# A change to a kernel

A Trainium2 kernel in Tile. Each change is traced through the code before it is run; then its result is given, and at the end why.

## The inputs

From the reference program:

~~~python
D_MODEL = 1024
BATCH = 1
SEQ = 256
DEPTH = 1
MIX_WIDTH = D_MODEL
HEAD_DIM = 64
ATTN_WIDTH = MIX_WIDTH // 2
GMLP_WIDTH = MIX_WIDTH - ATTN_WIDTH
N_ATTN_HEADS = ATTN_WIDTH // HEAD_DIM
N_GMLP_HEADS = GMLP_WIDTH // HEAD_DIM
GMLP_HEAD_DIM = GMLP_WIDTH // N_GMLP_HEADS
IN_PROJ_WIDTH = 3 * ATTN_WIDTH + 2 * GMLP_WIDTH
MOBA_BLOCK = 256
MOBA_TOPK = 3
Q_CHUNK = 32
GMLP_CHUNK = 128
D_FF = 2816
ROPE_THETA = 10000.0
NORM_EPS = 1e-6
N_MOD = 9
NEG_INF = -1e30
_first_inputs = first_inputs
_narrow_inputs = first_inputs
DEPTH_2 = 2
GRID_W = 64
CTX_LEN = 256
RMS_EPS = 1e-6
GN_EPS = 1e-6
NA_HEADS = 8
NA_HEAD_DIM = 64
NA_WIDTH = NA_HEADS * NA_HEAD_DIM
WIN_R = 8
WIN_C = 16
HY_WIDTH = D_MODEL - NA_WIDTH
HY_BANDS = 8
HY_EMB = 1 + 2 * HY_BANDS
HY_ORDER = 64
HY_TARGET = 1e-2
HY_FAST_PCT = 0.3
HY_SLOW_PCT = 1.5
EVEN_IN = 3 * NA_WIDTH + 3 * HY_WIDTH
EVEN_CAT = NA_WIDTH + HY_WIDTH
RET_HEADS = 4
RET_KEY_DIM = D_MODEL // RET_HEADS
RET_VAL_DIM = 2 * RET_KEY_DIM
def setup_inputs(seed=0):
    out = dict(first_inputs(seed))
    for name, value in second_inputs(seed + 1).items():
        if name != "x":
            out[name + "_2"] = value
    return out
def setup_inputs(seed=0):
    import zlib
    import numpy as np
    out = dict(_drawn_inputs(seed))
    spreads = {}
    factors = {'gmlp_ln_g': 3.032,
     'gmlp_ln_b': 2.913,
     'ctx_2': 24.954,
     'c_ctx_2': 15.047,
     'b_mod_2': 8.0,
     'norm_gain_2': 8.0,
     'na_q_gain_2': 64.0,
     'na_k_gain_2': 64.0,
     'na_rpb_2': 64.0,
     'hy_conv_b_2': 8.0,
     'hy_fw1_2': 8.0,
     'hy_fb1_2': 8.0,
     'hy_fw2_2': 7.957,
     'hy_fb2_2': 8.0,
     'hy_fw3_2': 7.97,
     'hy_fb3_2': 8.0,
     'hy_fw4_2': 7.992,
     'hy_freq_2': 8.0,
     'ret_logit_f_2': 43.832,
     'ret_logit_b_2': 43.352,
     'ret_in_2': 6.721,
     'ret_out_2': 6.771}
    for name, (base, spread) in spreads.items():
        noise = np.random.default_rng([zlib.crc32(name.encode()), seed]).standard_normal(out[name].shape)
        drawn = base * np.exp(spread * noise) if base else spread * noise
        out[name] = jnp.asarray(drawn.astype(out[name].dtype))
    for name, factor in factors.items():
        out[name] = (out[name] * factor).astype(out[name].dtype)
    return out
~~~

## The kernel

This version passes the check below. Parts that the changes do not touch are left out, as marked.

~~~python
import math
from contextlib import ExitStack
import numpy as np
import concourse.bass as bass
import concourse.tile as tile
from concourse import mybir
from concourse.masks import make_identity
F32 = mybir.dt.float32
F32R = mybir.dt.float32r
I32 = mybir.dt.int32
AF = mybir.ActivationFunctionType
OP = mybir.AluOpType
AX = mybir.AxisListType.X
P = 128
T = 256
D = 1024
ND = 8
FF = 2816
NF = 22
GROUPS = ((0, 8), (8, 16), (16, 22))
EPS = 1e-6
NEG = -1e30
VECS = (
# ... lines 24 to 30 left out
VOFF = {}
# ... lines 32 to 35 left out
NV = _o
PI_PARTS = []
# ... lines 38 to 44 left out
def _sin_coefs():
    x = np.cos(np.pi * (np.arange(400) + 0.5) / 400) * (math.pi / 2 * 1.01)
    s = x * x
    y = (np.sin(x) / x - 1.0) / s
    return [float(c) for c in np.polynomial.polynomial.polyfit(s, y, 5)]
SIN_C = _sin_coefs()
def trace(tc, A, dbg=None):
    nc = tc.nc
    es = ExitStack()
    vec = nc.vector
    act = nc.scalar
    pe = nc.tensor
    def pool(name, bufs=1, psum=False, stack=es):
        kw = {"space": bass.MemoryType.PSUM} if psum else {}
        return stack.enter_context(tc.tile_pool(name=name, bufs=bufs, **kw))
    def tl(pl, shape, dt, tag, bufs=None):
        kw = {} if bufs is None else {"bufs": bufs}
        return pl.tile(shape, dt, name=tag, tag=tag, **kw)
    def f32(ap):
        return ap.bitcast(F32)
    def dump(name, ap):
        if dbg is not None and name in dbg:
            nc.sync.dma_start(dbg[name], ap)
# ... lines 68 to 70 left out
    tpool = pool("tmp", 3)
    ps_mm = pool("psmm", 6, psum=True)
    ps_sm = pool("pssm", 2, psum=True)
    def bank(shape=None):
        return tl(ps_mm, shape or [P, 512], F32, "mm")
    def sbank(shape=None):
        return tl(ps_sm, shape or [P, 512], F32, "sm")
    vecs = tl(const, [P, NV], F32, "vecs")
    nc.scalar.dma_start(vecs, A["vecs"])
    def V(name, i=0, n=1):
        o, w = VOFF[name]
        return vecs[:, o + i:o + i + n]
# ... lines 83 to 87 left out
    yH = tl(const, [P, ND, 2 * T], F32R, "yH")
    yL = tl(const, [P, ND, 2 * T], F32R, "yL")
    def load_w(src, n):
        raw = tl(wpool, [P, 1024], F32, "wraw", 3)
        nc.sync.dma_start(raw[:, :n], src)
        H = tl(wpool, [P, 1024], F32R, "wH", 3)
        act.copy(H[:, :n], raw[:, :n])
        L = tl(wpool, [P, 1024], F32R, "wL", 3)
        vec.tensor_tensor(L[:, :n], raw[:, :n], f32(H[:, :n]), op=OP.subtract)
        return H, L
    def mm3(ps, aH, aL, bH, bL, start, stop):
        pe.matmul(ps, aH, bH, start=start, stop=False)
        pe.matmul(ps, aH, bL, start=False, stop=False)
        pe.matmul(ps, aL, bH, start=False, stop=stop)
    def split(H, L, x, copy=None):
        (copy or act.copy)(H, x)
        vec.tensor_tensor(L, x, f32(H), op=OP.subtract)
    def rsqrt(x, n, out=None):
        y = out if out is not None else tl(spool, [P, n], F32, f"rs_y{n}")
        t = tl(spool, [P, n], F32, f"rs_t{n}")
        xh = tl(spool, [P, n], F32, f"rs_x{n}")
        vec.tensor_scalar(y.bitcast(I32), x.bitcast(I32), -0.5, float(0x5F3759DF), op0=OP.mult, op1=OP.add)
        vec.tensor_scalar(xh, x, -0.5, None, op0=OP.mult)
        for _ in range(3):
            vec.tensor_tensor(t, y, y, op=OP.mult)
            vec.tensor_tensor(t, t, xh, op=OP.mult)
            vec.scalar_tensor_tensor(y, t, 1.5, y, op0=OP.add, op1=OP.mult)
        return y
    def mean_rsqrt(ps, n, count):
        x = tl(spool, [P, n], F32, f"mr_x{n}")
        vec.tensor_scalar(x, ps, 1.0 / count, EPS, op0=OP.mult, op1=OP.add)
        return rsqrt(x, n)
    mstack = ExitStack()
    mpool = pool("mods", stack=mstack)
    mod = {}
    modA = {}
    crow = {}
    for key in ("1", "l0", "c0", "l1", "c1"):
        mod[key] = tl(const, [P, 72], F32, f"mod_{key}")
        modA[key] = tl(const, [P, 24], F32, f"moda_{key}")
    def row_of(name):
        if name not in crow:
            t = tl(mpool, [P, D], F32, "crow", 2)
            src = A[name]
            nc.sync.dma_start(t, bass.AP(tensor=src.tensor, offset=src.offset, ap=[[0, P], [1, D]]))
            act.activation(t, t, AF.Silu)
            crow[name] = t
        return crow[name]
    units = []
    for ch in range(9):
        for j in range(8):
            units.append(("wada", ch, j, (("1", "c"),)))
    for ch in range(9):
        for j in range(8):
            units.append(("wmod0", ch, j, (("l0", "c_2"), ("c0", "c_ctx_2"))))
    for ch in range(9):
        for j in range(8):
            st = (("l1", "c_2"), ("c1", "c_ctx_2")) if ch < 5 else (("l1", "c_2"),)
            units.append(("wmod1", ch, j, st))
    gains = {"1": [("norm_ffn1", 0), ("norm_mix", 0), ("norm_ffn2", 0)]}
    for i in range(2):
        for k in ("l", "c"):
            gains[f"{k}{i}"] = [("norm_gain", (i * 3 + q) * 8) for q in range(3)]
    bias_of = {"1": "b_ada", "l0": "b_mod0", "c0": "b_mod0", "l1": "b_mod1", "c1": "b_mod1"}
    upos = [0]
    def pump(k):
        for _ in range(k):
            if upos[0] >= len(units):
                return
            src, ch, j, streams = units[upos[0]]
            upos[0] += 1
            raw = tl(mpool, [P, D], F32, "mraw", 3)
            nc.sync.dma_start(raw, A[src][ch * 8 + j])
            for key, c in streams:
                junk = tl(mpool, [P, D], F32, "mjunk", 1)
                vec.scalar_tensor_tensor(junk, raw, 1.0, row_of(c), op0=OP.mult, op1=OP.mult,
                                         accum_out=mod[key][:, ch * 8 + j:ch * 8 + j + 1])
            if j == 7:
                for key, c in streams:
                    m = mod[key][:, ch * 8:ch * 8 + 8]
                    vec.tensor_tensor(m, m, V(bias_of[key], ch * 8, 8), op=OP.add)
                    if ch in (1, 4, 7):
                        gn, go = gains[key][ch // 3]
                        vec.scalar_tensor_tensor(modA[key][:, ch // 3 * 8:ch // 3 * 8 + 8], m, 1.0,
                                                 V(gn, go, 8), op0=OP.add, op1=OP.mult)
                    if ch in (2, 8):
                        vec.tensor_scalar(m, m, 0.5, None, op0=OP.mult)
    def need(key, ch):
        base = {"1": 0, "l0": 72, "c0": 72, "l1": 144, "c1": 144}[key]
        n = base + ch * 8 + 8 - upos[0]
        if n > 0:
            pump(n)
    class Norm:
        def __init__(self, seg):
            self.sl = slice(seg * T, seg * T + T)
            self.acc = None
        def add(self, d):
            x = r[:, d, self.sl]
            if d == 0:
                self.acc = tl(tpool, [P, T], F32, "sqacc", 3)
                act.activation(self.acc, x, AF.Square)
                return
            sq = tl(tpool, [P, T], F32, "sq", 4)
            act.activation(sq, x, AF.Square)
            if d < ND - 1:
                vec.tensor_tensor(self.acc, self.acc, sq, op=OP.add)
            else:
                self.last = sq
        def finish(self):
            ps = sbank([P, 2])
            for tt in range(2):
                c = slice(tt * P, tt * P + P)
                pe.matmul(ps[:, tt:tt + 1], self.acc[:, c], ones1, start=True, stop=False)
                pe.matmul(ps[:, tt:tt + 1], self.last[:, c], ones1, start=False, stop=True)
            rs = mean_rsqrt(ps, 2, D)
            pb = sbank([P, T])
            for tt in range(2):
                pe.matmul(pb[:, tt * P:tt * P + P], rs[:, tt:tt + 1].to_broadcast([P, P]), ident,
                          start=True, stop=True)
            self.rb = pb
        def modulate(self, key, which):
            ch = which * 3
            need(key, ch + 1)
            for d in range(ND):
                a = modA[key][:, which * 8 + d:which * 8 + d + 1]
                sh = mod[key][:, ch * 8 + d:ch * 8 + d + 1]
                hn = tl(tpool, [P, T], F32, "hn", 3)
                vec.tensor_tensor(hn, r[:, d, self.sl], self.rb, op=OP.mult)
                act.activation(yH[:, d, self.sl], hn, AF.Identity, scale=a, bias=sh)
                yf = tl(tpool, [P, T], F32, "yf", 3)
                vec.tensor_scalar(yf, hn, a, sh, op0=OP.mult, op1=OP.add)
                vec.tensor_tensor(yL[:, d, self.sl], yf, f32(yH[:, d, self.sl]), op=OP.subtract)
    def norm_of(seg):
        n = Norm(seg)
        for d in range(ND):
            n.add(d)
        n.finish()
        return n
    def resid_add(ps, d, segs, keys, ch, norms):
        for s in segs:
            sl = slice(s * T, s * T + T)
            g = mod[keys[s]][:, ch * 8 + d:ch * 8 + d + 1]
            o = ps[:, sl] if len(segs) == 2 else ps[:, :T]
            vec.scalar_tensor_tensor(r[:, d, sl], o, g, r[:, d, sl], op0=OP.mult, op1=OP.add)
            if norms is not None:
                norms[s].add(d)
    def ffn(w_gu, w_dn, keys, gate_ch, segs, rate, norms):
        N = T * len(segs)
        joint = len(segs) == 2
        with ExitStack() as st:
            hp = pool("ffn_h", stack=st)
            nslot = 12 if joint else 24
            def up(f):
                pump(rate)
                gH, gL = load_w(A[w_gu][f], D)
                uH, uL = load_w(A[w_gu][NF + f], D)
                if joint:
                    pg = bank()
                    pu = bank()
                else:
                    pb = bank()
                    pg = pb[:, :T]
                    pu = pb[:, T:]
                for ps, H, L in ((pg, gH, gL), (pu, uH, uL)):
                    for k in range(ND):
                        w = slice(k * P, k * P + P)
                        mm3(ps, H[:, w], L[:, w], yH[:, k, :N], yL[:, k, :N], k == 0, k == ND - 1)
                sg = tl(tpool, [P, 512], F32, "sg", 2)
                act.activation(sg[:, :N], pg, AF.Silu)
                h = tl(tpool, [P, 512], F32, "hf", 2)
                vec.tensor_tensor(h[:, :N], sg[:, :N], pu, op=OP.mult)
                hH = tl(hp, [P, N], F32R, "hH", nslot)
                hL = tl(hp, [P, N], F32R, "hL", nslot)
                split(hH, hL, h[:, :N])
                return hH, hL
            def down(ps, d, k0, k1, hs, start, stop):
                H, L = load_w(A[w_dn][d][:, k0 * P:k1 * P], (k1 - k0) * P)
                for k in range(k0, k1):
                    w = slice((k - k0) * P, (k - k0) * P + P)
                    mm3(ps, H[:, w], L[:, w], hs[k][0], hs[k][1], start and k == k0, stop and k == k1 - 1)
            hs = {}
            if joint:
                for gi, (k0, k1) in enumerate(GROUPS):
                    for f in range(k0, k1):
                        hs[f] = up(f)
                    for key in keys:
                        need(key, gate_ch)
                    last = gi == len(GROUPS) - 1
                    for d in range(ND):
                        pump(rate)
                        ps = bank()
                        down(ps, d, k0, k1, hs, True, True)
                        resid_add(ps, d, segs, keys, gate_ch, norms if last else None)
            else:
                for f in range(NF):
                    hs[f] = up(f)
                need(keys[segs[0]], gate_ch)
                for d in range(ND):
                    pump(rate)
                    ps = bank([P, T])
                    for gi, (k0, k1) in enumerate(GROUPS):
                        down(ps, d, k0, k1, hs, gi == 0, gi == len(GROUPS) - 1)
                    resid_add(ps, d, segs, keys, gate_ch, norms)
    def out_proj(w, nk, H_of, L_of, N, segs, keys, ch, norms):
        for s in segs:
            need(keys[s], ch)
        for d in range(ND):
            ps = bank([P, N])
            for k0 in range(0, nk, 8):
                H, L = load_w(A[w][d][:, k0 * P:(k0 + 8) * P], D)
                for k in range(k0, k0 + 8):
                    c = slice((k - k0) * P, (k - k0) * P + P)
                    mm3(ps, H[:, c], L[:, c], H_of(k), L_of(k), k == 0, k == nk - 1)
            resid_add(ps, d, segs, keys, ch, norms)
    def proj_tm(w, n, tiles):
        out = [bank() for _ in tiles]
        for kk in range(4):
            H, L = load_w(A[w][n, kk], D)
            for j in range(2):
                k = 2 * kk + j
                c = slice(j * 512, j * 512 + 512)
                for ps, t in zip(out, tiles):
                    tk = slice(t * P, t * P + P)
                    mm3(ps, yH[:, k, tk], yL[:, k, tk], H[:, c], L[:, c], k == 0, k == ND - 1)
        return out
    def proj_fm(ps, w, n, sl):
        H, L = load_w(A[w][n], D)
        for k in range(ND):
            c = slice(k * P, k * P + P)
            mm3(ps, H[:, c], L[:, c], yH[:, k, sl], yL[:, k, sl], k == 0, k == ND - 1)
    def transpose4(src, out_copy, n=4):
        pt = bank()
        for j in range(n):
            pe.transpose(pt[:, j * P:j * P + P], src(j), ident)
        out_copy(pt[:, :n * P].rearrange("p (n q) -> p n q", n=n))
    fpool_stack = ExitStack()
    specp = pool("spec", stack=fpool_stack)
    specA = tl(specp, [P, 2, 512], F32, "specA")
    specB = tl(specp, [P, 2, 512], F32, "specB")
    specC = tl(specp, [P, 512], F32, "specC")
    def filter_spectrum():
        with ExitStack() as st:
            fp = pool("filt", stack=st)
            fwd = tl(fp, [P, 2, 512], F32, "dft_f")
            nc.sync.dma_start(fwd, A["dft_f"])
# ... lines 333 to 341 left out
            MAGIC = 12582912.0
            for li in range(3):
                K = 32 if li == 0 else 64
# ... lines 345 to 398 left out
            vec.tensor_scalar(m1, V("mask0"), -1.0, 1.0, op0=OP.mult, op1=OP.add)
            vec.tensor_scalar(specC, specA[:, 0, :], V("mask0"), None, op0=OP.mult)
            vec.scalar_tensor_tensor(specC, ps, m1, specC, op0=OP.mult, op1=OP.add)
        dump("d_specA", specA)
        dump("d_specB", specB)
    nc.scalar.dma_start(r[:, :, :T], A["xT"])
    pump(16)
    n0 = norm_of(0)
    n0.modulate("1", 0)
    nc.gpsimd.dma_start(r[:, :, T:], A["ctxT"])
    nm = [Norm(0)]
    ffn("w1_gu", "w1_dn", ["1"], 2, [0], 1, nm)
    dump("d_h1", r[:, :, :T])
    filter_spectrum()
    nm[0].finish()
    nm[0].modulate("1", 1)
    with ExitStack() as st:
        mp = pool("mix1", stack=st)
        wk = pool("mix1w", 3, stack=st)
        cs = tl(mp, [P, 2, 2, 32], F32, "rope")
        nc.gpsimd.dma_start(cs, A["rope1"])
        mask = tl(mp, [P, T], F32, "cmask")
        nc.gpsimd.dma_start(mask, A["cmask"])
# ... lines 422 to 429 left out
        for qi in range(2):
            pump(3)
            out = proj_tm("w_in", qi, (0, 1))
            dstT = tl(mp, [P, 4, T], F32, f"qkT{qi}")
            for tt in range(2):
                pv = out[tt].rearrange("p (h s e) -> p h s e", h=8, s=2)
                x1, x2 = pv[:, :, 0, :], pv[:, :, 1, :]
                c = cs[:, tt, 0, :].rearrange("p (o e) -> p o e", o=1).to_broadcast([P, 8, 32])
                s = cs[:, tt, 1, :].rearrange("p (o e) -> p o e", o=1).to_broadcast([P, 8, 32])
                rot = tl(wk, [P, 8, 2, 32], F32, "rot", 2)
                ta = tl(wk, [P, 8, 32], F32, "rota", 2)
                tb = tl(wk, [P, 8, 32], F32, "rotb", 2)
                vec.tensor_tensor(ta, x1, c, op=OP.mult)
                vec.tensor_tensor(tb, x2, s, op=OP.mult)
                vec.tensor_tensor(rot[:, :, 0, :], ta, tb, op=OP.subtract)
                ta = tl(wk, [P, 8, 32], F32, "rota", 2)
                tb = tl(wk, [P, 8, 32], F32, "rotb", 2)
                vec.tensor_tensor(ta, x2, c, op=OP.mult)
                vec.tensor_tensor(tb, x1, s, op=OP.mult)
                vec.tensor_tensor(rot[:, :, 1, :], ta, tb, op=OP.add)
                rf = rot.rearrange("p h s e -> p (h s e)")
                tk = slice(tt * P, tt * P + P)
# ... lines 452 to 456 left out
        for tt in range(2):
            t = tl(mp, [P, 512], F32, f"v1_{tt}")
            act.copy(t, out[tt])
            vt.append(t)
        def att1(qt):
            nk = (qt + 1) * P
            po = bank()
            rsum = tl(spool, [P, 8], F32, "sm_sum8")
            for h in range(8):
                rows = slice((h % 2) * 64, (h % 2) * 64 + 64)
                ps = bank([P, T])
                pe.matmul(ps[:, :nk], qT[rows, h // 2, qt * P:qt * P + P], kT[rows, h // 2, :nk],
                          start=True, stop=True)
                s = tl(wk, [P, T], F32, "a1s")
                vec.scalar_tensor_tensor(s[:, :nk], ps[:, :nk], 0.125, mask[:, T - nk:], op0=OP.mult, op1=OP.add)
                nmx = tl(spool, [P, 1], F32, "nmx")
                vec.tensor_reduce(nmx, s[:, :nk], AX, OP.max, negate=True)
                act.activation(s[:, :nk], s[:, :nk], AF.Exp, bias=nmx, accum_out=rsum[:, h:h + 1])
                pT = tl(wk, [P, 2, P], F32, "a1pT", 2)
                transpose4(lambda j: s[:, j * P:j * P + P], lambda pt: act.copy(pT[:, :qt + 1, :], pt), qt + 1)
                for kt in range(qt + 1):
                    pe.matmul(po[:, h * 64:h * 64 + 64], pT[:, kt, :], vt[kt][:, h * 64:h * 64 + 64],
                              start=kt == 0, stop=kt == qt)
            rin = tl(spool, [P, 8], F32, "sm_rin8")
            vec.reciprocal(rin, rsum)
            o = tl(mp, [P, 512], F32, "at1", 2)
            vec.tensor_tensor(o.rearrange("p (h e) -> p h e", h=8), po.rearrange("p (h e) -> p h e", h=8),
                              rin.rearrange("p (h o) -> p h o", o=1).to_broadcast([P, 8, 64]), op=OP.mult)
            return o
        def rms_rows(x, row):
            sq = tl(tpool, [P, 512], F32, "sg", 2)
            ss = tl(spool, [P, 1], F32, "rmss")
            act.activation(sq, x, AF.Square, accum_out=ss)
            rs = mean_rsqrt(ss, 1, 512)
            vec.scalar_tensor_tensor(x, x, rs, lnb[:, row, :], op0=OP.mult, op1=OP.mult)
# ... lines 492 to 499 left out
        for tt in range(2):
            t = tl(mp, [P, 512], F32, f"g1_{tt}")
            act.activation(t, gv[tt], AF.Gelu_apprx_tanh)
            gt.append(t)
        merged = []
        ats = [att1(qt) for qt in range(2)]
        for tt in range(2):
            pump(3)
            t = gt[tt]
            st6 = tl(spool, [P, 6], F32, "bn6")
# ... lines 510 to 528 left out
        for tt in range(2):
            rms_rows(ats[tt], 2)
            tk = slice(tt * P, tt * P + P)
            for half, x in ((0, ats[tt]), (1, merged[tt])):
                transpose4(lambda j: x[:, j * P:j * P + P],
                           lambda pt: split(yH[:, half * 4:half * 4 + 4, tk], yL[:, half * 4:half * 4 + 4, tk], pt))
        pump(6)
        nm = [Norm(0)]
        out_proj("w_out", 8, lambda k: yH[:, k, :T], lambda k: yL[:, k, :T], T, [0], ["1"], 5, nm)
    dump("d_h2", r[:, :, :T])
    nm[0].finish()
    nm[0].modulate("1", 2)
    nm = [Norm(0)]
    ffn("w2_gu", "w2_dn", ["1"], 8, [0], 1, nm)
    dump("d_h3r", r[:, :, :T])
    nm[0].finish()
    for d in range(ND):
        vec.scalar_tensor_tensor(r[:, d, :T], r[:, d, :T], V("norm_final", d), nm[0].rb, op0=OP.mult, op1=OP.mult)
    dump("d_x1", r[:, :, :T])
    kk0 = ["l0", "c0"]
    nC = norm_of(1)
    nC.modulate("c0", 0)
    nL = norm_of(0)
    nL.modulate("l0", 0)
    nm = [Norm(0), Norm(1)]
    ffn("fa0_gu", "fa0_dn", kk0, 2, [0, 1], 1, nm)
    dump("d_a0", r)
    nm[0].finish()
    nm[0].modulate("l0", 1)
    nm[1].finish()
    nm[1].modulate("c0", 1)
    with ExitStack() as st:
        mp = pool("mix2", stack=st)
        hyx0 = tl(mp, [P, 4, 512], F32, "hyx0")
        hyz = tl(mp, [P, 4, 512], F32, "hyz")
        with ExitStack() as st2:
            ap_ = pool("att2", stack=st2)
            wk = pool("att2w", 2, stack=st2)
            qkT = [tl(ap_, [P, 4, 512], F32, f"qk2T{i}") for i in range(2)]
# ... lines 568 to 596 left out
            def att2(qt, hb, po):
                lat = qt < 2
                for h in range(hb * 4, hb * 4 + 4):
                    rows = slice((h % 2) * 64, (h % 2) * 64 + 64)
                    qs = qT[rows, h // 2, qt * P:qt * P + P]
                    s = tl(wk, [P, 512], F32, "a2s", 3)
                    if lat:
                        ps = bank()
                        pe.matmul(ps, qs, kT[rows, h // 2, :], start=True, stop=True)
                        bt = tl(tpool, [P, T], F32, "hn", 3)
                        nc.sync.dma_start(bt, A["nabias"][h, qt])
                        vec.scalar_tensor_tensor(s[:, :T], ps[:, :T], 0.125, bt, op0=OP.mult, op1=OP.add)
                        act.activation(s[:, T:], ps[:, T:], AF.Copy, scale=0.125)
                        nk, kts = 512, (0, 1, 2, 3)
                    else:
                        ps = bank([P, T])
                        pe.matmul(ps, qs, kT[rows, h // 2, T:], start=True, stop=True)
# ... lines 614 to 629 left out
            def conv(n, dst):
                pump(1)
                ps = bank()
                proj_fm(ps, "even_hy", n, slice(0, 512))
                act.activation(dst, ps, AF.Identity, scale=V("conv_w1", n), bias=V("conv_b", n))
                d2 = dst.rearrange("p (s t) -> p s t", s=2)
                p2 = ps.rearrange("p (s t) -> p s t", s=2)
                vec.scalar_tensor_tensor(d2[:, :, 1:], p2[:, :, :T - 1], V("conv_w0", n), d2[:, :, 1:],
                                         op0=OP.mult, op1=OP.add)
                vec.scalar_tensor_tensor(d2[:, :, :T - 1], p2[:, :, 1:], V("conv_w2", n), d2[:, :, :T - 1],
                                         op0=OP.mult, op1=OP.add)
# ... lines 641 to 656 left out
        with ExitStack() as st2:
            hp = pool("hy", stack=st2)
            fwd = tl(hp, [P, 2, 512], F32, "dft_f")
            nc.sync.dma_start(fwd, A["dft_f"])
            inv = tl(hp, [P, 4, T], F32, "dft_i")
            nc.sync.dma_start(inv, A["dft_i"])
            pump(8)
            for s in range(2):
                zt = tl(hp, [P, 2, 512], F32, "zt", 2)
                for tt in range(2):
                    tk = slice(s * T + tt * P, s * T + tt * P + P)
                    transpose4(lambda j: hyz[:, j, tk],
                               lambda pt: act.copy(zt[:, tt, :].rearrange("p (n q) -> p n q", n=4), pt))
                Y = tl(hp, [P, 4, 512], F32, "hyY", 2)
# ... lines 671 to 699 left out
        nm = [Norm(0), Norm(1)]
# ... lines 701 to 703 left out
    nm[0].finish()
    nm[0].modulate("l0", 2)
    nm[1].finish()
    nm[1].modulate("c0", 2)
    nm = [Norm(0), Norm(1)]
    ffn("fb0_gu", "fb0_dn", kk0, 8, [0, 1], 1, nm)
    dump("d_b0", r)
    kk1 = ["l1", "c1"]
    nm[0].finish()
    nm[0].modulate("l1", 0)
    nm[1].finish()
    nm[1].modulate("c1", 0)
    nm = [Norm(0), Norm(1)]
    ffn("fa1_gu", "fa1_dn", kk1, 2, [0, 1], 1, nm)
    dump("d_a1", r)
    pump(len(units))
    mstack.close()
    nm[0].finish()
    nm[0].modulate("l1", 1)
    nm[1].finish()
    nm[1].modulate("c1", 1)
    with ExitStack() as st:
# ... lines 726 to 734 left out
        vec.tensor_tensor(ab, ab, lg, op=OP.min)
# ... lines 736 to 738 left out
        vec.tensor_scalar(u, e, 1.0, None, op0=OP.add)
        lu = tl(mp, [P, 8], F32, "lg_l")
        act.activation(lu, u, AF.Ln)
        vec.tensor_scalar(u, u, 1.0, None, op0=OP.subtract)
        z = tl(mp, [P, 8], F32, "lg_z")
        vec.tensor_scalar(z, u, 0.0, None, op0=OP.is_equal)
        vec.tensor_tensor(u, u, z, op=OP.add)
        rc = tl(mp, [P, 8], F32, "lg_r")
        vec.reciprocal(rc, u)
        vec.tensor_tensor(lu, lu, rc, op=OP.mult)
        vec.tensor_tensor(lu, lu, z, op=OP.add)
        vec.tensor_tensor(lu, lu, e, op=OP.mult)
        vec.tensor_scalar(lg, lg, 0.0, None, op0=OP.min)
        vec.tensor_tensor(lg, lg, lu, op=OP.subtract)
        dump("d_lg", lg)
        DL = tl(mp, [P, 4, 384], F32, "decL")
        DC = tl(mp, [P, 4, 384], F32, "decC")
        with ExitStack() as st2:
# ... lines 757 to 759 left out
            for h in range(4):
                for dst, o in ((DL, 0), (DC, 2)):
# ... lines 762 to 768 left out
                    vec.tensor_scalar(dst[:, h, :], dst[:, h, :], 1.0 / 16.0, None, op0=OP.mult)
        wk = pool("retw", 2, stack=st)
        cos, sin = cs[:, 0, :], cs[:, 1, :]
        def rope2(dst, p0, p1):
            ta = tl(tpool, [P, T], F32, "sq", 4)
            tb = tl(tpool, [P, T], F32, "yf", 3)
            vec.tensor_tensor(ta, p0, cos, op=OP.mult)
            vec.tensor_tensor(tb, p1, sin, op=OP.mult)
            vec.tensor_tensor(dst[:, 0, :T], ta, tb, op=OP.subtract)
            ta = tl(tpool, [P, T], F32, "sq", 4)
            tb = tl(tpool, [P, T], F32, "yf", 3)
            vec.tensor_tensor(ta, p0, sin, op=OP.mult)
            vec.tensor_tensor(tb, p1, cos, op=OP.mult)
            vec.tensor_tensor(dst[:, 1, :T], ta, tb, op=OP.add)
        for h in range(4):
            kT = tl(wk, [P, 2, 512], F32, "kT")
# ... lines 785 to 807 left out
            for jt in range(4):
                ps = bank([P, T])
                for j in range(2):
                    pe.matmul(ps, kT[:, j, jt * P:jt * P + P], qT[:, j, :], start=j == 0, stop=j == 1)
                src = DL if jt < 2 else DC
                o = P - (jt % 2) * P
                x = tl(tpool, [P, T], F32, "hn", 3)
                vec.tensor_tensor(x, ps, src[:, h, o:o + T], op=OP.mult)
                a = tl(wk, [P, T], F32R, "rpH", 6)
                b = tl(wk, [P, T], F32R, "rpL", 6)
                split(a, b, x)
                pH.append(a)
                pL.append(b)
# ... lines 821 to 841 left out
                def evac(pt):
                    m = tl(tpool, [P, 512], F32, "hf", 2).rearrange("p (n q) -> p n q", n=4)
                    for j in range(4):
                        vec.tensor_tensor(m[:, j, :], pt[:, j, :], sgs[j][:, ti], op=OP.mult)
                    split(mH[:, 4 * h:4 * h + 4, ti], mL[:, 4 * h:4 * h + 4, ti], m)
                transpose4(lambda j: yn[:, j * P:j * P + P], evac)
        nm = [Norm(0)]
        out_proj("ret_out", 16, lambda k: mH[:, k, :], lambda k: mL[:, k, :], T, [0], kk1, 5, nm)
    dump("d_x1m", r)
    nm[0].finish()
    nm[0].modulate("l1", 2)
    ffn("fb1_gu", "fb1_dn", kk1, 8, [0], 0, None)
    for d in range(0, ND, 2):
        nc.sync.dma_start(A["out"][:, d:d + 2, :], r[:, d:d + 2, :T])
    es.close()
def _fm(v):
    v = np.asarray(v).reshape(-1)
    return v.reshape(-1, P).T
def _ws(w):
    k, n = w.shape
    return w.reshape(k // P, P, n // P, P).transpose(2, 1, 0, 3).reshape(n // P, P, k)
def _wm(w):
    k, n = w.shape
    return w.reshape(k // 256, 2, P, n // 512, 512).transpose(3, 0, 2, 1, 4).reshape(n // 512, k // 256, P, 1024)
def _wt(w):
    k, n = w.shape
    return w.T.reshape(n // P, P, k)
def _constants():
    f = np.float32
    out = {}
    L = T
    t = np.arange(L, dtype=f) * f(1.0 / (L - 1))
    t[-1] = 1.0
    st = np.arange(7, dtype=f) / f(7)
# ... lines 876 to 884 left out
    st = np.arange(512, dtype=np.float64) / 511
# ... lines 886 to 918 left out
def _na_index():
    q = np.arange(T)
    r, c = q // 64, q % 64
    st = np.clip(c - 8, 0, 48)
    dr = r[None, :] - r[:, None] + 7
    dc = c[None, :] - c[:, None] + 15
    inside = (c[None, :] >= st[:, None]) & (c[None, :] < st[:, None] + 16)
    return np.where(inside, dr * 31 + np.clip(dc, 0, 30), 15 * 31)
# ... lines 927 to 945 left out
    for n, src in (("xT", "x"), ("ctxT", "ctx_2")):
# ... lines 947 to 977 left out
def kernel(**inputs):
# ... lines 979 to 982 left out
    for name, a in prepare({k: np.asarray(v) for k, v in inputs.items()}).items():
        arrays[f"in_{name}_dram"] = a
        aps[name] = nc.dram_tensor(f"in_{name}_dram", a.shape, mybir.dt.from_np(a.dtype), kind="ExternalInput").ap()
    aps["out"] = nc.dram_tensor("out_0_dram", (P, ND, T), F32, kind="ExternalOutput").ap()
# ... lines 987 to 992 left out
~~~

## The check

Each version is built for the chip and then run in the instruction-level simulator with its race detector on. The run must end, and the outputs must be finite and agree with the reference within bounds. A version can fail by a data race, a semaphore race, a deadlock, NaN or inf, wrong values, a read of memory that it has not written, or a refusal by the build. The simulator fills memory that was never written with NaN and refuses most reads of bytes that still belong to an earlier tile. Tile gives a tile its slot at its first write; tiles of one tag take their slots in the order in which the code first writes them, while other ready work may be reordered; a deadlock over slots is found when the kernel is built.

## Change 1, to the kernel above

~~~diff
--- before.py
+++ after.py
@@ -134,16 +134,25 @@
             crow[name] = t
         return crow[name]
     units = []
-    for ch in range(9):
-        for j in range(8):
-            units.append(("wada", ch, j, (("1", "c"),)))
-    for ch in range(9):
-        for j in range(8):
-            units.append(("wmod0", ch, j, (("l0", "c_2"), ("c0", "c_ctx_2"))))
-    for ch in range(9):
-        for j in range(8):
-            st = (("l1", "c_2"), ("c1", "c_ctx_2")) if ch < 5 else (("l1", "c_2"),)
-            units.append(("wmod1", ch, j, st))
+    def chunks(src, streams, *chs):
+        for ch in chs:
+            for j in range(8):
+                units.append((src, ch, j, streams))
+    s1 = (("1", "c"),)
+    s0 = (("l0", "c_2"), ("c0", "c_ctx_2"))
+    sB = (("l1", "c_2"), ("c1", "c_ctx_2"))
+    chunks("wada", s1, 0, 1, 2, 3, 4)
+    chunks("wmod0", s0, 0, 1)
+    chunks("wada", s1, 5, 6, 7)
+    chunks("wmod0", s0, 2)
+    chunks("wada", s1, 8)
+    chunks("wmod0", s0, 3, 4, 5, 6, 7, 8)
+    chunks("wmod1", sB, 0, 1, 2, 3, 4)
+    chunks("wmod1", sB[:1], 5, 6, 7, 8)
+    upto = {}
+    for i, (_, ch, _, streams) in enumerate(units):
+        for key, _ in streams:
+            upto[key, ch] = i + 1
     gains = {"1": [("norm_ffn1", 0), ("norm_mix", 0), ("norm_ffn2", 0)]}
     for i in range(2):
         for k in ("l", "c"):
@@ -172,11 +181,10 @@
                                                  V(gn, go, 8), op0=OP.add, op1=OP.mult)
                     if ch in (2, 8):
                         vec.tensor_scalar(m, m, 0.5, None, op0=OP.mult)
+    def pump_to(n):
+        pump(max(0, int(n) - upos[0]))
     def need(key, ch):
-        base = {"1": 0, "l0": 72, "c0": 72, "l1": 144, "c1": 144}[key]
-        n = base + ch * 8 + 8 - upos[0]
-        if n > 0:
-            pump(n)
+        pump_to(upto[key, ch])
     class Norm:
         def __init__(self, seg):
             self.sl = slice(seg * T, seg * T + T)
@@ -211,12 +219,11 @@
             for d in range(ND):
                 a = modA[key][:, which * 8 + d:which * 8 + d + 1]
                 sh = mod[key][:, ch * 8 + d:ch * 8 + d + 1]
-                hn = tl(tpool, [P, T], F32, "hn", 3)
-                vec.tensor_tensor(hn, r[:, d, self.sl], self.rb, op=OP.mult)
-                act.activation(yH[:, d, self.sl], hn, AF.Identity, scale=a, bias=sh)
-                yf = tl(tpool, [P, T], F32, "yf", 3)
-                vec.tensor_scalar(yf, hn, a, sh, op0=OP.mult, op1=OP.add)
-                vec.tensor_tensor(yL[:, d, self.sl], yf, f32(yH[:, d, self.sl]), op=OP.subtract)
+                u = tl(tpool, [P, T], F32, "hn", 4)
+                vec.scalar_tensor_tensor(u, r[:, d, self.sl], a, self.rb, op0=OP.mult, op1=OP.mult)
+                act.activation(yH[:, d, self.sl], u, AF.Identity, bias=sh)
+                vec.scalar_tensor_tensor(yL[:, d, self.sl], u, sh, f32(yH[:, d, self.sl]),
+                                         op0=OP.add, op1=OP.subtract)
     def norm_of(seg):
         n = Norm(seg)
         for d in range(ND):
@@ -231,63 +238,81 @@
             vec.scalar_tensor_tensor(r[:, d, sl], o, g, r[:, d, sl], op0=OP.mult, op1=OP.add)
             if norms is not None:
                 norms[s].add(d)
-    def ffn(w_gu, w_dn, keys, gate_ch, segs, rate, norms):
+    def ffn_steps(hp, nslot, w_gu, w_dn, keys, gate_ch, segs, norms, grouped):
         N = T * len(segs)
+        ys = slice(segs[0] * T, segs[0] * T + N)
+        def up(f):
+            gH, gL = load_w(A[w_gu][f], D)
+            uH, uL = load_w(A[w_gu][NF + f], D)
+            if N == 512:
+                pg = bank()
+                pu = bank()
+            else:
+                pb = bank()
+                pg = pb[:, :T]
+                pu = pb[:, T:]
+            for ps, H, L in ((pg, gH, gL), (pu, uH, uL)):
+                for k in range(ND):
+                    w = slice(k * P, k * P + P)
+                    mm3(ps, H[:, w], L[:, w], yH[:, k, ys], yL[:, k, ys], k == 0, k == ND - 1)
+            sg = tl(tpool, [P, 512], F32, "sg", 2)
+            act.activation(sg[:, :N], pg, AF.Silu)
+            h = tl(tpool, [P, 512], F32, "hf", 2)
+            vec.tensor_tensor(h[:, :N], sg[:, :N], pu, op=OP.mult)
+            hH = tl(hp, [P, N], F32R, "hH", nslot)
+            hL = tl(hp, [P, N], F32R, "hL", nslot)
+            split(hH, hL, h[:, :N])
+            return hH, hL
+        def down(ps, d, k0, k1, hs, start, stop):
+            H, L = load_w(A[w_dn][d][:, k0 * P:k1 * P], (k1 - k0) * P)
+            for k in range(k0, k1):
+                w = slice((k - k0) * P, (k - k0) * P + P)
+                mm3(ps, H[:, w], L[:, w], hs[k][0], hs[k][1], start and k == k0, stop and k == k1 - 1)
+        hs = {}
+        if grouped:
+            for gi, (k0, k1) in enumerate(GROUPS):
+                for f in range(k0, k1):
+                    hs[f] = up(f)
+                    yield
+                for s in segs:
+                    need(keys[s], gate_ch)
+                for d in range(ND):
+                    ps = bank([P, N])
+                    down(ps, d, k0, k1, hs, True, True)
+                    resid_add(ps, d, segs, keys, gate_ch, norms if gi == len(GROUPS) - 1 else None)
+                    yield
+        else:
+            for f in range(NF):
+                hs[f] = up(f)
+                yield
+            for s in segs:
+                need(keys[s], gate_ch)
+            for d in range(ND):
+                ps = bank([P, N])
+                for gi, (k0, k1) in enumerate(GROUPS):
+                    down(ps, d, k0, k1, hs, gi == 0, gi == len(GROUPS) - 1)
+                resid_add(ps, d, segs, keys, gate_ch, norms)
+                yield
+    def ffn(w_gu, w_dn, keys, gate_ch, segs, to, norms, filler=None, rate=0.0):
         joint = len(segs) == 2
         with ExitStack() as st:
             hp = pool("ffn_h", stack=st)
-            nslot = 12 if joint else 24
-            def up(f):
-                pump(rate)
-                gH, gL = load_w(A[w_gu][f], D)
-                uH, uL = load_w(A[w_gu][NF + f], D)
-                if joint:
-                    pg = bank()
-                    pu = bank()
-                else:
-                    pb = bank()
-                    pg = pb[:, :T]
-                    pu = pb[:, T:]
-                for ps, H, L in ((pg, gH, gL), (pu, uH, uL)):
-                    for k in range(ND):
-                        w = slice(k * P, k * P + P)
-                        mm3(ps, H[:, w], L[:, w], yH[:, k, :N], yL[:, k, :N], k == 0, k == ND - 1)
-                sg = tl(tpool, [P, 512], F32, "sg", 2)
-                act.activation(sg[:, :N], pg, AF.Silu)
-                h = tl(tpool, [P, 512], F32, "hf", 2)
-                vec.tensor_tensor(h[:, :N], sg[:, :N], pu, op=OP.mult)
-                hH = tl(hp, [P, N], F32R, "hH", nslot)
-                hL = tl(hp, [P, N], F32R, "hL", nslot)
-                split(hH, hL, h[:, :N])
-                return hH, hL
-            def down(ps, d, k0, k1, hs, start, stop):
-                H, L = load_w(A[w_dn][d][:, k0 * P:k1 * P], (k1 - k0) * P)
-                for k in range(k0, k1):
-                    w = slice((k - k0) * P, (k - k0) * P + P)
-                    mm3(ps, H[:, w], L[:, w], hs[k][0], hs[k][1], start and k == k0, stop and k == k1 - 1)
-            hs = {}
-            if joint:
-                for gi, (k0, k1) in enumerate(GROUPS):
-                    for f in range(k0, k1):
-                        hs[f] = up(f)
-                    for key in keys:
-                        need(key, gate_ch)
-                    last = gi == len(GROUPS) - 1
-                    for d in range(ND):
-                        pump(rate)
-                        ps = bank()
-                        down(ps, d, k0, k1, hs, True, True)
-                        resid_add(ps, d, segs, keys, gate_ch, norms if last else None)
-            else:
-                for f in range(NF):
-                    hs[f] = up(f)
-                need(keys[segs[0]], gate_ch)
-                for d in range(ND):
-                    pump(rate)
-                    ps = bank([P, T])
-                    for gi, (k0, k1) in enumerate(GROUPS):
-                        down(ps, d, k0, k1, hs, gi == 0, gi == len(GROUPS) - 1)
-                    resid_add(ps, d, segs, keys, gate_ch, norms)
+            steps = ffn_steps(hp, 12 if joint else 24, w_gu, w_dn, keys, gate_ch, segs, norms, joint)
+            n = NF + ND * (len(GROUPS) if joint else 1)
+            first = upos[0]
+            owed = 0.0
+            for i in range(n):
+                pump_to(first + (to - first) * (i + 1) / n)
+                next(steps)
+                owed += rate
+                while filler is not None and owed >= 1.0:
+                    owed -= 1.0
+                    next(filler, None)
+            for _ in steps:
+                pass
+    def run(gen, n):
+        for _ in range(n):
+            next(gen, None)
     def out_proj(w, nk, H_of, L_of, N, segs, keys, ch, norms):
         for s in segs:
             need(keys[s], ch)
@@ -320,11 +345,6 @@
         for j in range(n):
             pe.transpose(pt[:, j * P:j * P + P], src(j), ident)
         out_copy(pt[:, :n * P].rearrange("p (n q) -> p n q", n=n))
-    fpool_stack = ExitStack()
-    specp = pool("spec", stack=fpool_stack)
-    specA = tl(specp, [P, 2, 512], F32, "specA")
-    specB = tl(specp, [P, 2, 512], F32, "specB")
-    specC = tl(specp, [P, 512], F32, "specC")
     def filter_spectrum():
         with ExitStack() as st:
             fp = pool("filt", stack=st)
@@ -406,12 +426,19 @@
     n0 = norm_of(0)
     n0.modulate("1", 0)
     nc.gpsimd.dma_start(r[:, :, T:], A["ctxT"])
+    kk0 = ["l0", "c0"]
+    fstack = ExitStack()
+    fillp = pool("fill_h", stack=fstack)
+    nmC = [None, Norm(1)]
+    fill = ffn_steps(fillp, 10, "fa0_gu", "fa0_dn", kk0, 2, [1], nmC, True)
     nm = [Norm(0)]
-    ffn("w1_gu", "w1_dn", ["1"], 2, [0], 1, nm)
+    ffn("w1_gu", "w1_dn", ["1"], 2, [0], upto["c0", 1], nm)
     dump("d_h1", r[:, :, :T])
-    filter_spectrum()
     nm[0].finish()
     nm[0].modulate("1", 1)
+    nC = norm_of(1)
+    nC.modulate("c0", 0)
+    run(fill, 2)
     with ExitStack() as st:
         mp = pool("mix1", stack=st)
         wk = pool("mix1w", 3, stack=st)
@@ -430,6 +457,7 @@
         for qi in range(2):
             pump(3)
             out = proj_tm("w_in", qi, (0, 1))
+            run(fill, 1)
             dstT = tl(mp, [P, 4, T], F32, f"qkT{qi}")
             for tt in range(2):
                 pv = out[tt].rearrange("p (h s e) -> p h s e", h=8, s=2)
@@ -502,7 +530,10 @@
             act.activation(t, gv[tt], AF.Gelu_apprx_tanh)
             gt.append(t)
         merged = []
-        ats = [att1(qt) for qt in range(2)]
+        ats = []
+        for qt in range(2):
+            ats.append(att1(qt))
+            run(fill, 2)
         for tt in range(2):
             pump(3)
             t = gt[tt]
@@ -532,32 +563,40 @@
             for half, x in ((0, ats[tt]), (1, merged[tt])):
                 transpose4(lambda j: x[:, j * P:j * P + P],
                            lambda pt: split(yH[:, half * 4:half * 4 + 4, tk], yL[:, half * 4:half * 4 + 4, tk], pt))
-        pump(6)
+        pump_to(upto["1", 7])
+        run(fill, 2)
         nm = [Norm(0)]
         out_proj("w_out", 8, lambda k: yH[:, k, :T], lambda k: yL[:, k, :T], T, [0], ["1"], 5, nm)
     dump("d_h2", r[:, :, :T])
     nm[0].finish()
     nm[0].modulate("1", 2)
+    run(fill, 2)
     nm = [Norm(0)]
-    ffn("w2_gu", "w2_dn", ["1"], 8, [0], 1, nm)
+    ffn("w2_gu", "w2_dn", ["1"], 8, [0], upto["1", 8], nm, fill, 0.9)
     dump("d_h3r", r[:, :, :T])
     nm[0].finish()
     for d in range(ND):
         vec.scalar_tensor_tensor(r[:, d, :T], r[:, d, :T], V("norm_final", d), nm[0].rb, op0=OP.mult, op1=OP.mult)
     dump("d_x1", r[:, :, :T])
-    kk0 = ["l0", "c0"]
-    nC = norm_of(1)
-    nC.modulate("c0", 0)
     nL = norm_of(0)
     nL.modulate("l0", 0)
-    nm = [Norm(0), Norm(1)]
-    ffn("fa0_gu", "fa0_dn", kk0, 2, [0, 1], 1, nm)
+    run(fill, 100)
+    fstack.close()
+    nm = [Norm(0)]
+    ffn("fa0_gu", "fa0_dn", kk0, 2, [0], upto["l0", 4], nm)
     dump("d_a0", r)
+    nm.append(nmC[1])
+    nm[1].finish()
+    nm[1].modulate("c0", 1)
     nm[0].finish()
     nm[0].modulate("l0", 1)
-    nm[1].finish()
-    nm[1].modulate("c0", 1)
+    fpool_stack = ExitStack()
+    specp = pool("spec", stack=fpool_stack)
+    specA = tl(specp, [P, 2, 512], F32, "specA")
+    specB = tl(specp, [P, 2, 512], F32, "specB")
+    specC = tl(specp, [P, 512], F32, "specC")
     with ExitStack() as st:
+        filter_spectrum()
         mp = pool("mix2", stack=st)
         hyx0 = tl(mp, [P, 4, 512], F32, "hyx0")
         hyz = tl(mp, [P, 4, 512], F32, "hyz")
@@ -603,8 +642,8 @@
                     if lat:
                         ps = bank()
                         pe.matmul(ps, qs, kT[rows, h // 2, :], start=True, stop=True)
-                        bt = tl(tpool, [P, T], F32, "hn", 3)
-                        nc.sync.dma_start(bt, A["nabias"][h, qt])
+                        bt = tl(tpool, [P, T], F32, "hn", 4)
+                        nc.gpsimd.dma_start(bt, A["nabias"][h, qt])
                         vec.scalar_tensor_tensor(s[:, :T], ps[:, :T], 0.125, bt, op0=OP.mult, op1=OP.add)
                         act.activation(s[:, T:], ps[:, T:], AF.Copy, scale=0.125)
                         nk, kts = 512, (0, 1, 2, 3)
@@ -660,7 +699,7 @@
             nc.sync.dma_start(fwd, A["dft_f"])
             inv = tl(hp, [P, 4, T], F32, "dft_i")
             nc.sync.dma_start(inv, A["dft_i"])
-            pump(8)
+            pump_to(upto["c0", 7])
             for s in range(2):
                 zt = tl(hp, [P, 2, 512], F32, "zt", 2)
                 for tt in range(2):
@@ -706,7 +745,7 @@
     nm[1].finish()
     nm[1].modulate("c0", 2)
     nm = [Norm(0), Norm(1)]
-    ffn("fb0_gu", "fb0_dn", kk0, 8, [0, 1], 1, nm)
+    ffn("fb0_gu", "fb0_dn", kk0, 8, [0, 1], upto["c1", 2], nm)
     dump("d_b0", r)
     kk1 = ["l1", "c1"]
     nm[0].finish()
@@ -714,7 +753,7 @@
     nm[1].finish()
     nm[1].modulate("c1", 0)
     nm = [Norm(0), Norm(1)]
-    ffn("fa1_gu", "fa1_dn", kk1, 2, [0, 1], 1, nm)
+    ffn("fa1_gu", "fa1_dn", kk1, 2, [0, 1], len(units), nm)
     dump("d_a1", r)
     pump(len(units))
     mstack.close()
@@ -771,12 +810,12 @@
         cos, sin = cs[:, 0, :], cs[:, 1, :]
         def rope2(dst, p0, p1):
             ta = tl(tpool, [P, T], F32, "sq", 4)
-            tb = tl(tpool, [P, T], F32, "yf", 3)
+            tb = tl(tpool, [P, T], F32, "yf", 2)
             vec.tensor_tensor(ta, p0, cos, op=OP.mult)
             vec.tensor_tensor(tb, p1, sin, op=OP.mult)
             vec.tensor_tensor(dst[:, 0, :T], ta, tb, op=OP.subtract)
             ta = tl(tpool, [P, T], F32, "sq", 4)
-            tb = tl(tpool, [P, T], F32, "yf", 3)
+            tb = tl(tpool, [P, T], F32, "yf", 2)
             vec.tensor_tensor(ta, p0, sin, op=OP.mult)
             vec.tensor_tensor(tb, p1, cos, op=OP.mult)
             vec.tensor_tensor(dst[:, 1, :T], ta, tb, op=OP.add)
@@ -811,7 +850,7 @@
                     pe.matmul(ps, kT[:, j, jt * P:jt * P + P], qT[:, j, :], start=j == 0, stop=j == 1)
                 src = DL if jt < 2 else DC
                 o = P - (jt % 2) * P
-                x = tl(tpool, [P, T], F32, "hn", 3)
+                x = tl(tpool, [P, T], F32, "hn", 4)
                 vec.tensor_tensor(x, ps, src[:, h, o:o + T], op=OP.mult)
                 a = tl(wk, [P, T], F32R, "rpH", 6)
                 b = tl(wk, [P, T], F32R, "rpL", 6)
@@ -850,7 +889,7 @@
     dump("d_x1m", r)
     nm[0].finish()
     nm[0].modulate("l1", 2)
-    ffn("fb1_gu", "fb1_dn", kk1, 8, [0], 0, None)
+    ffn("fb1_gu", "fb1_dn", kk1, 8, [0], len(units), None)
     for d in range(0, ND, 2):
         nc.sync.dma_start(A["out"][:, d:d + 2, :], r[:, d:d + 2, :T])
     es.close()
~~~

### Trace

1. The hunks, in order:
 - Units: the `units` list is rebuilt by `chunks`, with `wmod0` chunks between `wada` chunks. `upto` replaces `base` in `need`. This touches pool `mods`: tags `crow` (2 slots), `mraw` (3), `mjunk` (1).
 - `modulate`: `hn` goes from 3 to 4 buffers, and `yf` leaves it. It writes `yH`, `yL` and reads `r`, `modA`, `mod`, the PSUM tile `rb`.
 - `ffn`: becomes the generator `ffn_steps` plus a driver with `to`, `filler`, `rate`. Tags are `hH`, `hL`, `sg`, `hf`, `wraw`, `wH`, `wL`, and PSUM `mm`.
 - `specp` and its three tiles move to just before mix2, and `filter_spectrum` moves with them.
 - A context FFN, `fill`, runs on segment 1 with pool `fill_h` (10 slots) and norm `nmC`. It is spread over mix1 and `w2`.
 - att2: `bt` moves to the gpsimd DMA queue and `hn` 4.
 - `pump` counts become `pump_to`.
 - Later `ffn` calls get new targets; `rope2` uses `yf` 2; the retention mask product uses `hn` 4.

2. Units by number. `chunks("wada", s1, 0, 1, 2, 3, 4)` gives units 0 to 39. `wmod0` 0, 1 gives 40 to 55. `wada` 5, 6, 7 gives 56 to 79. `wmod0` 2 gives 80 to 87, `wada` 8 gives 88 to 95, `wmod0` 3 to 8 gives 96 to 143, `wmod1` gives 144 to 215. The total is 216, as before. `upto["1", 1]` = 16, `upto["c0", 1]` = 56, `upto["1", 8]` = 96. The key/chunk coverage is unchanged, and `wmod1` still drops `c1` from chunk 5 on. The post-processing at `j == 7` uses `ch` and `streams` of the same unit, so chunk order does not hurt its values.

3. Pump trips in the first FFN. `pump(16)` leaves `upos` at 16, and `need("1", 1)` adds nothing. With `to` = 56 and `n = NF + ND` = 30: i = 0 targets int(17.33) = 17. At i = 17 the target is 16 + 24 = 40, so all of units 0 to 39 are issued. At i = 18 it is int(41.33) = 41, and unit 40 is issued, the first `wmod0` unit. At i = 29 it reaches 56. The gate `need("1", 2)` needs 24 units and comes after i = 22 has been targeted, so it is met already.

4. Do the rows behind these units fit their slots? `row_of` is not altered: `t = tl(mpool, [P, D], F32, "crow", 2)`, cached by `crow[name] = t`. Three names exist: `c`, `c_2`, `c_ctx_2`. In the old order `c` was last read by unit 71, and `c_2` and `c_ctx_2` were first written at unit 72. Two slots were enough there, since `c` was finished before the third row was needed.
 In the new order unit 0 writes `c` (slot A). Unit 40, stream `("l0", "c_2")`, writes `c_2` (slot B). Unit 40, stream `("c0", "c_ctx_2")`, calls `row_of("c_ctx_2")`, whose first write is `nc.sync.dma_start(t, ...)` and needs a third slot.

5. When do A and B become free? A tile is released only after all its accessors. `c` is read by `wada` units 56 to 79 and 88 to 95, so its last accessor is the multiply of unit 95. `c_2` is read through unit 215. So the third row waits for unit 95 at the earliest.

6. Could the scheduler run units 56 to 95 ahead of the second stream of unit 40, and so break the wait? Each multiply first writes `junk = tl(mpool, [P, D], F32, "mjunk", 1)`. Tiles of one tag are first written in the code's order. The junk of unit 40's second stream precedes the junk of unit 41 and everything after it. Its only writer is the `scalar_tensor_tensor` that reads the `c_ctx_2` row. That row has no slot, so this junk is not written, so the junk of unit 56 is not either, and unit 95 never reads `c`. `mraw` closes the same way: unit 40's raw stays held and three slots run out at unit 43. The cycle is: row `c_ctx_2` waits for the release of `c`; the release of `c` waits for unit 95; unit 95 waits for junk order behind unit 40; unit 40 waits for row `c_ctx_2`. No schedule avoids it, and all its lines are printed.

7. `modulate`. Old: (r·rb)·a + sh. New: `u` = (r·a)·rb, then + sh by ScalarE, and `yL` = (u + sh) − yH on VectorE. The values agree up to rounding, and `yL` takes up the difference from the rounded `yH`. Only one tensor input of the first instruction is PSUM (`self.rb`), which the Trainium skill's PSUM page allows; `a` and `sh` are [P, 1] fp32 scalars. `yH` is written before `yL` reads it. This closes.

8. The filler's data. It reads `yH[:, k, ys]` with `ys` = 256 to 512, written by `nC.modulate("c0", 0)` before `run(fill, 2)`. Mix1 writes only `tk` columns below 256 of `yH`. Its residuals touch `r[:, d, T:]`, while main touches `:T`. `ctxT` is loaded before `norm_of(1)`. In `resid_add`, `len(segs) == 1` takes `ps[:, :T]`, and `norms[1]` is `nmC[1]`. This closes.

9. Filler length: 22 + 24 = 46 yields. Slots: the first group has 8 tiles of `hH` against 10, and groups follow each other, so two from the next group fit before the first downs finish with the old ones. Downs precede later ups in code and free them. `run(fill, 100)` exhausts the generator before `fstack.close()`. `need("c0", 2)` inside calls `pump_to(88)`, which is legal though early.

10. `nmC[1]` keeps its last `sq` and `sqacc` across the later `ffn` on segment 0, where seven more `sq` tiles pass through four slots. Slots come from a free pool, so three remain for rotation, and main's own last tile holds one more at the end. No wait is left over from the printed code.

11. Space. `fill_h` is 10 × 1 KiB × 2 = 20 KiB and `spec`'s 10 KiB leaves during that span. The full total includes pools in omitted lines and cannot be formed. `filter_spectrum` itself is partly left out; its tiles `specA` to `specC` are now allocated before the call, so the names bind in time.

12. Weighing. The slot cycle of steps 4 to 6 is met in the first FFN, depends on no timing, and shows when the build schedules slots. The remaining places give no certain fault; a space refusal stays possible but cannot be shown. The forecast is a build that finds a deadlock over the `crow` slots.

Verdict before the run: it deadlocks (chance of passing: 3 in 100).

### Result

The version deadlocked.

~~~text
DeadlockException: Deadlock detected!
Tile crow_1605 (needed by I-1606, InstDMACopy from kernel.py::132) is waiting for a slot of tag 'crow' (without tag= or offset=, a tile's tag is its name) of pool 'mods' (bufs=2); all of that tag's slots are held by crow_102, crow_1600.
Tile mraw_1759 (needed by I-1760, InstDMACopy from kernel.py::169) is waiting for a slot of tag 'mraw' (without tag= or offset=, a tile's tag is its name) of pool 'mods' (bufs=3); all of that tag's slots are held by mraw_1597, mraw_1678, mraw_1753.
Tile wH_2903 (needed by I-2904, InstTensorCopy from kernel.py::94) is waiting for a slot of tag 'wH' (without tag= or offset=, a tile's tag is its name) of pool 'wts' (bufs=3); all of that tag's slots are held by wH_2828, wH_2834, wH_2897.
Tile wraw_3029 (needed by I-3030, InstDMACopy from kernel.py::92) is waiting for a slot of tag 'wraw' (without tag= or offset=, a tile's tag is its name) of pool 'wts' (bufs=3); all of that tag's slots are held by wraw_2901, wraw_2993, wraw_3011.
If the tiles on a line above must be live at the same time, raise bufs= for their tag or give some of them another tag.
  line 1026, in kernel: with tile.TileContext(nc) as tc:
~~~

## Trying a fix

Steps 4 to 6 found this: crow_102 (`c`) and crow_1600 (`c_2`) hold both `crow` slots, and crow_1605 (`c_ctx_2`) waits; mraw_1759 and the `wH`, `wraw` waits follow. The cache must forget its least recently used row and reload it, which spares a third slot's 4 KiB.

~~~diff
--- before.py
+++ after.py
@@ -127,11 +127,14 @@
         modA[key] = tl(const, [P, 24], F32, f"moda_{key}")
     def row_of(name):
-        if name not in crow:
+        t = crow.pop(name, None)
+        if t is None:
+            if len(crow) == 2:
+                del crow[next(iter(crow))]
             t = tl(mpool, [P, D], F32, "crow", 2)
             src = A[name]
             nc.sync.dma_start(t, bass.AP(tensor=src.tensor, offset=src.offset, ap=[[0, P], [1, D]]))
             act.activation(t, t, AF.Silu)
-            crow[name] = t
-        return crow[name]
+        crow[name] = t
+        return t
     units = []
     def chunks(src, streams, *chs):
~~~

At unit 40 `c_ctx_2` displaces `c`, whose last reader is now unit 39; unit 56 reloads `c`. Every displaced row has only earlier readers, so each slot wait points backwards. At most two rows are live, and six reloads follow at units 56, 80, 88 and 96. SBUF use stays that of the change. The remaining risks are its unseen space total, with `fill_h` beside `ffn_h`, and a second fault in the filler that the early deadlock hid. Chance of passing: 80 in 100.

The patched version passed the check.

The run confirms that the evicting cache orders and computes correctly in the simulator; it was not run on a chip. It cures the fault and keeps the unit order and the filler. It gives up keeping each row cached, with six extra loads and Silu passes. "must forget" is too strong: a third `crow` slot would also break the cycle, space permitting.

## Why change 1 failed

The rule comes from the setup text: a tile takes its slot at its first write, and tiles of one tag are first written in code order, so a row can wait only for a slot whose last reader does not itself wait behind that row.

On a chip. The build stops while the instructions are being ordered, so no program exists and nothing reaches a chip.

The trace in hindsight. The forecast was right. Steps 4 to 6 decided it and hold. The message bears out the wait for the third row and the prediction that "three slots run out at unit 43". The target counts recompute: 17 at i = 0, 40 at i = 17, 41 at i = 18. The space doubt of steps 11 and 12 is settled by the patched version, which keeps every pool and slot count of the change and passed. The slot reasoning of steps 9 and 10 is supported by the same run, which keeps the filler with 10 slots.

To carry over. When work units that share cached tiles are reordered, recount for each tile of the tag its first write and its last reader in the new order; if more are live together than `bufs`, and the last reader of every held tile is kept behind the waiting write, by whatever chain of waits (here the one-buffer tag `mjunk`, and `mraw` once its three slots run out), the slots deadlock.
